# A change to a kernel

A Trainium2 kernel in raw Bass. Each change is traced through the code before it is run; then its result is given, and at the end why.

## The inputs

From the reference program:

~~~python
D_MODEL = 1024
BATCH = 1
SEQ = 256
DEPTH = 1
DEC_BATCH = 8
DEC_SEQ = 8
PAST_LEN = 2048
PAGE_SIZE = 128
D_CONV = D_MODEL // 2
CONV_WIDTH = 3
D_POOL = D_MODEL // 2
POOL_WINDOWS = (2, 4, 8, 16)
N_POOL_GROUPS = len(POOL_WINDOWS)
POOL_GROUP = D_POOL // N_POOL_GROUPS
POOL_HIST = max(POOL_WINDOWS) - 1
D_IN_PROJ = 3 * D_CONV + D_POOL + 2 * D_MODEL
SPLITS = [D_CONV, 2 * D_CONV, 3 * D_CONV, 3 * D_CONV + D_POOL, 3 * D_CONV + D_POOL + D_MODEL]
N_EXPERTS = 32
TOP_K = 4
D_EXPERT = D_MODEL
SWIGLU_LIMIT = 7.0
SWIGLU_ALPHA = 1.702
MOE_BLOCK = 128
LN_EPS = 1e-5
DEEPNORM_ALPHA = (2 * DEPTH) ** 0.25
DEEPNORM_BETA = (8 * DEPTH) ** -0.25
kernel_name = "hybrid_conv_pool_moe_decode_step"
_drawn_inputs = setup_inputs
def setup_inputs(seed: int = 0) -> dict:
    key = jax.random.key(seed)
    ks = jax.random.split(key, 26)
    def nrm(k, shape, scale):
        return jax.random.normal(k, shape, jnp.float32) * scale
    L, D, E, F = DEPTH, D_MODEL, N_EXPERTS, D_EXPERT
    return {
        "x_prompt": nrm(ks[0], (BATCH, SEQ, D), 1.0),
        "x_sample": nrm(ks[1], (DEC_BATCH, DEC_SEQ, D), 1.0),
        "c_prompt": nrm(ks[2], (BATCH, D), 1.0),
        "c_sample": nrm(ks[3], (DEC_BATCH, D), 1.0),
        "state_conv": nrm(ks[4], (L, DEC_BATCH, CONV_WIDTH - 1, D_CONV), 1.0),
        "state_pool": nrm(ks[5], (L, DEC_BATCH, POOL_HIST, D_POOL), 1.0),
        "w_ada": nrm(ks[6], (L, D, 6 * D), 0.5 * D ** -0.5),
        "b_ada": nrm(ks[7], (L, 6 * D), 0.02),
        "w_in": nrm(ks[8], (L, D, D_IN_PROJ), D ** -0.5),
        "conv_w": nrm(ks[9], (L, CONV_WIDTH, D_CONV), CONV_WIDTH ** -0.5),
        "w_out_a": nrm(ks[10], (L, D_CONV, D), D_CONV ** -0.5),
        "w_pool": nrm(ks[11], (L, N_POOL_GROUPS, POOL_GROUP, POOL_GROUP), POOL_GROUP ** -0.5),
        "ls_pool": 1.0 + nrm(ks[12], (L, D_POOL), 0.02),
        "w_out_b": nrm(ks[13], (L, D_POOL, D), D_POOL ** -0.5),
        "w_o": nrm(ks[14], (L, D, D), DEEPNORM_BETA * D ** -0.5),
        "ln1_g": 1.0 + nrm(ks[15], (L, D), 0.02),
        "ln1_b": nrm(ks[16], (L, D), 0.02),
        "w_router": nrm(ks[17], (L, D, E), D ** -0.5),
        "b_router": nrm(ks[18], (L, E), 0.01),
        "w_up": nrm(ks[19], (L, E, D, 2 * F), D ** -0.5),
        "b_up": nrm(ks[20], (L, E, 2 * F), 0.02),
        "w_down": nrm(ks[21], (L, E, F, D), DEEPNORM_BETA * F ** -0.5),
        "b_down": nrm(ks[22], (L, E, D), 0.02),
        "ln2_g": 1.0 + nrm(ks[23], (L, D), 0.02),
        "ln2_b": nrm(ks[24], (L, D), 0.02),
    }
def setup_inputs(seed=0):
    import zlib
    import numpy as np
    out = dict(_drawn_inputs(seed))
    spreads = {}
    factors = {'ls_pool': 33.834,
     'b_router': 26.016,
     'b_up': 26.596,
     'b_down': 42.538,
     'ln2_g': 24.454,
     'ln2_b': 23.958,
     'ln1_g': 2.679,
     'state_conv': 4.571,
     'ln1_b': 5.989}
    for name, (base, spread) in spreads.items():
        noise = np.random.default_rng([zlib.crc32(name.encode()), seed]).standard_normal(out[name].shape)
        drawn = base * np.exp(spread * noise) if base else spread * noise
        out[name] = __import__('jax').numpy.asarray(drawn.astype(out[name].dtype))
    for name, factor in factors.items():
        out[name] = (out[name] * factor).astype(out[name].dtype)
    return out
~~~

## The kernel

This version passes the check below. Parts that the changes do not touch are left out, as marked.

~~~python
from contextlib import ExitStack
import numpy as np
import concourse.bass as bass
from concourse import mybir
F32R = mybir.dt.float32r
F32 = mybir.dt.float32
BF16 = mybir.dt.bfloat16
I32 = mybir.dt.int32
U32 = mybir.dt.uint32
ALU = mybir.AluOpType
ACT = mybir.ActivationFunctionType
AX_X = mybir.AxisListType.X
P = 128
D = 1024
DC = 512
KC = D // P
NP_TOK = 256
NSEQ, TSEQ = 8, 8
NS_TOK = NSEQ * TSEQ
NT = NP_TOK + NS_TOK
ROWS = (P, P, NS_TOK)
NC_ROWS = 1 + NSEQ
HIST_C, HIST_P = 2, 15
WINDOWS = (2, 4, 8, 16)
E = 32
TOPK = 4
SLOTS = 64
MAXR = -(-NT // SLOTS)
NROUND = 64
LIMIT, SWISH = 7.0, 1.702
EPS = 1e-5
ALPHA = 2.0 ** 0.25
C_ID, C_MOD, C_ONE, C_IOTA, C_INV = 0, 128, 256, 257, 578
C_SEL = C_INV + 4 * HIST_P
C_SLOT = C_SEL + E
C_BF = C_SLOT + 4 * SLOTS + 1
BF_TRI, BF_TRI2, BF_ONE, BF_TRI1, BF_N = 0, 128, 256, 384, 416
C_N = C_BF + BF_N // 2
RING = 6
CH = 4096
UP_CHUNKS, DOWN_CHUNKS = 4, 4
EXPERT_CHUNKS = UP_CHUNKS + DOWN_CHUNKS
FRONT_CHUNKS = 24
ADA_N = ((0, 1, 2, 3), (7, 9, 11, 13), (15, 17, 19, 21))
IN_N = (4, 5, 6, 8, 10, 12, 14, 16)
OUTA_N, OUTB_N = 18, 20
O_N = (22, 23)
SPLIT_N = IN_N + (OUTA_N, OUTB_N)
FRONT_SLOT = (0, 1, 2, 3, 4, 5, 0, 1, 4, 1, 5, 1, 0, 1, 4, 1, 5, 1, 0, 1, 4, 1, 2, 0)
HIGH_SLOT = (2, 3)
ROW_SLOT = (5, 1)
EXPERT_SLOT = (3, 4, 2, 0, 5, 1)
IN_ORDER = (1, 2, 0, 3, 4, 5, 6, 7)
EARLY = ["c_T", "chan_T"] + [f"x_T{k}" for k in range(KC)] + ["ada0", "conv_hist_T", "mod_T", "pool_hist_T"]
STATES = ("state_cp", "state_cs", "state_pp", "state_ps")
PROJ = [f"proj{4 * m4 + j}" for m4 in IN_ORDER for j in range(4)]
PROJ[28:28] = [f"pool{g}" for g in range(4)] + list(STATES)
LATE = (
    [f"out_a{m}" for m in range(8)] + [f"out_b{m}" for m in range(8)]
    + ["o00", "o01", "o2", "o10", "o11", "v_T00", "v_T01", "logits0", "v_T20", "v_T21", "logits2", "v_T10", "v_T11",
       "logits1", "rank", "counts", "bounds", "table", "rank_T", "gate_T"]
)
FRONT = (
    [(name, n % 8) for n, name in enumerate(EARLY)]
    + [("ada1", 7), ("ada2", 7)]
    + [(name, (n + 6) % 7) for n, name in enumerate(PROJ)]
    + [(name, n % 8) for n, name in enumerate(LATE)]
)
FRONT.insert(FRONT.index(("o11", 4)) + 1, ("o12", 7))
B_UP, B_X, B_DOWN, B_T, B_XT, B_C = (0, 1), 4, 2, 3, 5, (6, 7)
PER_ROUND = [1, 1, 1, 2, 1, 2, 3, 3]
TILE_ORDER = (0, 2, 1)
LAST_PIECES = ((0, 512), (512, 768), (768, 1024))
PART_AT = ((0, 1, 2), (3, 4, 5), (6, 7, 7))
PARTS = tuple((t, q) for q in range(3) for t in TILE_ORDER)
RESTS = PARTS[:6]
GATHER = tuple((t, PART_AT[t][q], ROWS[t]) for t in (0, 1) for q in range(3)) + ((2, 6, P), (2, 7, NS_TOK))
def in_bank(bank):
    return [name for name, b in FRONT if b == bank]
def front_place(name):
    bank = dict(FRONT)[name]
    return bank, in_bank(bank).index(name)
def front_uses(bank):
    return len(in_bank(bank))
def program(nc, a, o):
    ctx = ExitStack()
    with ctx:
        def sb(name, shape, dt=F32):
            return ctx.enter_context(nc.sbuf_tensor(name, shape, dt))
        def sem(name):
            return ctx.enter_context(nc.semaphore(name))
        start = -(-nc.sbuf_base // 32) * 32
        ring = sb("ring", [P, RING, CH])
        front = sb("front", [P, 18720])
        hx = sb("hx", [P, 3, D])
        parts_home = sb("parts_home", [P, 4 * D])
        const = sb("const", [P, C_N])
        small = sb("small", [P, 700])
        table = sb("table", [1, 192], I32)
        top_index = sb("top_index", [P, 3, 8], U32)
        mod_rows = nc.dram_tensor("mod_rows", [NC_ROWS, 6 * D], F32)
        bank = [ctx.enter_context(nc.psum_tensor(f"bank{b}", [P, 512], F32)) for b in range(8)]
        def region(t, at, *shape):
            n = int(np.prod(shape))
            v = t[:, at:at + n]
            if len(shape) == 2:
                return v.rearrange("p (a b) -> p a b", a=shape[0])
            if len(shape) == 3:
                return v.rearrange("p (a b c) -> p a b c", a=shape[0], b=shape[1])
            return v
        ident = const[:, C_ID:C_ID + P]
        iota = const[:, C_IOTA:C_IOTA + NT]
        rank_of_slot = const[:, C_IOTA + 1:C_IOTA + 1 + NT]
# ... lines 114 to 156 left out
        V = region(front, 0, 3, D)
# ... lines 158 to 165 left out
        S = region(front, 6472, 3 * SLOTS // 2).bitcast(BF16).rearrange("p (t s) -> p t s", t=3)
# ... lines 167 to 171 left out
        sig = region(front, 9316, 2, 256)
        act_rows = region(front, 9828, 512)
        act_T = region(front, 10340, 4, P)
        x_T = region(front, 10852, 4, P)
        route_parts = region(front, 7632, NT).bitcast(BF16)
# ... lines 177 to 179 left out
        Y = region(front, 14180, 6, 512)
# ... lines 181 to 196 left out
        L = region(front, 17272, 3, E)
# ... lines 198 to 208 left out
        base_f = region(front, 17870, NROUND)
        bank_full = [sem(f"bank_full{b}") for b in range(8)]
        bank_free = [sem(f"bank_free{b}") for b in range(8)]
        chunk_landed = [sem(f"chunk_landed{s}") for s in range(RING)]
# ... lines 213 to 251 left out
        u_prompt_ready = sem("u_prompt_ready")
        u_sample_ready = sem("u_sample_ready")
        ones_ready = sem("ones_ready")
        sqrt_ready = sem("sqrt_ready")
        scale2_landed = [sem("scale2_prompt_landed"), sem("scale2_sample_landed")]
        sqrt_table = sem("sqrt_table")
        rstd_ready = sem("rstd_ready")
        row_normed = sem("row_normed")
        o2_moved = sem("o2_moved")
        norm1_again = sem("norm1_again")
        h_step = sem("h_step")
        h_ready = sem("h_ready")
        exp_ready = sem("exp_ready")
        mask_ready = sem("mask_ready")
        rounds_ready = sem("rounds_ready")
        passed_ready = sem("passed_ready")
        table_ready = sem("table_ready")
        parts_step = sem("parts_step")
        b_down_landed = sem("b_down_landed")
        softmax_ready = sem("softmax_ready")
        S_first_ready = sem("S_first_ready")
        rank_rows_ready = sem("rank_rows_ready")
        cleared = sem("cleared")
        sums_cleared = sem("sums_cleared")
        gate_high_ready = sem("gate_high_ready")
        sel_ready = sem("sel_ready")
        S_ready = sem("S_ready")
        route_ready = sem("route_ready")
        onehot_ready = sem("onehot_ready")
        x_rows_ready = sem("x_rows_ready")
        xT_ready = sem("xT_ready")
        glu_ready = sem("glu_ready")
        sig_ready = sem("sig_ready")
        act_ready = sem("act_ready")
        actT_ready = sem("actT_ready")
        O_high_ready = sem("O_high_ready")
        O_low_ready = sem("O_low_ready")
        y_ready = sem("y_ready")
        sum_step = sem("sum_step")
        pairs_ready = sem("pairs_ready")
        y_stored = sem("y_stored")
        block = ctx.enter_context(nc.Block())
        def front_slot(n):
            return FRONT_SLOT[n]
        def in_slot(n):
            return [m for m in range(n + 1) if front_slot(m) == front_slot(n)]
        def landed_by(n):
            return 16 * len([m for m in in_slot(n) if m != IN_N[0]])
        def last_in_slot(s):
            return max(n for n in range(FRONT_CHUNKS) if front_slot(n) == s)
        def expert_chunk_at(c):
            if c < UP_CHUNKS:
                return ring[:, EXPERT_SLOT[c], :]
            s, half = divmod(c - UP_CHUNKS, 2)
            return ring[:, EXPERT_SLOT[UP_CHUNKS + s], half * 2048:(half + 1) * 2048]
        def last_result(n):
            if n in (3, 13, 21):
                return f"ada{(3, 13, 21).index(n)}"
            if n in IN_N:
                return f"proj{4 * IN_ORDER[IN_N.index(n)] + 3}"
            return {OUTA_N: "out_a7", OUTB_N: "out_b7", O_N[1]: "o12"}.get(n)
        def wait_chunk_read(eng, n):
            if last_result(n) is None:
                eng.wait_ge(chunk_used[front_slot(n)], len([m for m in in_slot(n) if last_result(m) is None]))
            else:
                wait_full(eng, last_result(n))
        LAST_PROJ = f"proj{4 * IN_ORDER[7] + 3}"
        def wait_full(eng, name):
            b, n = front_place(name)
            eng.wait_ge(bank_full[b], n + 1)
            return bank[b]
        def wait_read(eng, name):
            b, n = front_place(name)
            eng.wait_ge(bank_free[b], n + 1)
        @block.sync
        def _(sp):
            w_ada = a["w_ada"][0].rearrange("(k p) n -> p k n", p=P)
            w_in = a["w_in"][0].rearrange("(k p) n -> p k n", p=P)
            def front_chunk(n, src, shape):
                s = front_slot(n)
                if n == O_N[0]:
                    wait_full(sp, "out_a7")
                if len(in_slot(n)) > 1:
                    wait_chunk_read(sp, in_slot(n)[-2])
                dst = ring[:, s, :].rearrange("p (a b) -> p a b", a=shape[0])
                sp.dma_start(dst, src).then_inc(chunk_landed[s], 16)
            def ada_chunk(third, i):
                front_chunk(ADA_N[third][i], w_ada[:, 2 * i:2 * i + 2, third * 2048:(third + 1) * 2048], (2, 2048))
            def in_chunk(i):
                m = IN_ORDER[i]
                front_chunk(IN_N[i], w_in[:, :, m * 512:(m + 1) * 512], (8, 512))
            def x_rows_in():
                sp.dma_start(hx[:, 0:2, :], a["x_prompt"][0].rearrange("(t p) d -> p t d", p=P)).then_inc(x_landed, 16)
                sp.dma_start(hx[0:NS_TOK, 2, :], a["x_sample"].rearrange("s t d -> (s t) d")).then_inc(x_landed, 16)
            def store_mod(n):
                wait_read(sp, f"ada{n}")
                for q in range(4):
                    sp.dma_start(mod_rows[:, n * 2048 + q * 512:n * 2048 + (q + 1) * 512],
                                 mod[32 * q:32 * q + NC_ROWS, n, :]).then_inc(mod_stored, 16)
# ... lines 351 to 383 left out
            def o_chunk(i):
                front_chunk(O_N[i], a["w_o"][0, i * 512:(i + 1) * 512, :].rearrange("(k p) n -> p k n", p=P), (4, D))
# ... lines 386 to 389 left out
            def prompt_rows(at, to, landed):
                sp.dma_start(ring[:, ROW_SLOT[0], at - 2 * D:to - 2 * D], mod_rows[0, at:to].partition_broadcast(P)).then_inc(landed, 16)
            def sample_rows(at, to, landed):
                for s in range(NSEQ):
                    sp.dma_start(ring[TSEQ * s:TSEQ * (s + 1), ROW_SLOT[1], at - 2 * D:to - 2 * D],
                                 mod_rows[1 + s, at:to].partition_broadcast(TSEQ)).then_inc(landed, 16)
# ... lines 396 to 406 left out
            def expert_chunk(c, e):
                if c < UP_CHUNKS:
                    src = a["w_up"][0].rearrange("e (k p b) m -> p e k (b m)", k=UP_CHUNKS, p=P)[:, e, c]
                else:
                    src = a["w_down"][0].rearrange("e (m p b) n -> p e m (b n)", m=DOWN_CHUNKS, p=P)[:, e, c - UP_CHUNKS]
                sp.dma_start(expert_chunk_at(c), src).then_inc(expert_landed[c], 16)
            for c in range(EXPERT_CHUNKS):
                s = EXPERT_SLOT[c if c < UP_CHUNKS else UP_CHUNKS + (c - UP_CHUNKS) // 2]
                if s in ROW_SLOT:
                    sp.wait_ge(v_ready, 6)
                elif s == HIGH_SLOT[1]:
                    wait_full(sp, "out_b7")
                else:
                    wait_chunk_read(sp, last_in_slot(s))
                expert_chunk(c, 0)
            sp.wait_ge(table_ready, 1)
            ends_with = {UP_CHUNKS - 1: B_UP[1], EXPERT_CHUNKS - 1: B_DOWN}
            def store_outputs():
                outs = (o["y_p"][0, 0:P], o["y_p"][0, P:2 * P])
                for t in range(2):
                    sp.wait_ge(y_ready, t + 1)
                    sp.dma_start(outs[t], out_rows[:, t, :]).then_inc(y_stored, 16)
                sp.wait_ge(y_ready, 3)
                y_s = o["y_s"].rearrange("s t d -> (s t) d")
                for h in range(2):
                    sp.dma_start(y_s[:, h * 512:(h + 1) * 512], out_rows[NS_TOK * h:NS_TOK * (h + 1), 2, 0:512]).then_inc(y_stored, 16)
                sp.wait_ge(y_stored, 16 * 4)
            with sp.Fori(1, E) as e:
                rounds_done = sp.value_load(table[0:1, bass.ds(e + 127, 1)], min_val=1, max_val=52)
                for c in range(EXPERT_CHUNKS):
                    if c in ends_with:
                        sp.wait_ge(bank_full[ends_with[c]], rounds_done + front_uses(ends_with[c]))
                    else:
                        sp.wait_ge(expert_used[c], rounds_done)
                    expert_chunk(c, e)
            store_outputs()
        @block.gpsimd
        def _(pool):
            pool.dma_start(w_pool, a["w_pool"][0].rearrange("g c d -> c g d")).then_inc(pool_w_landed, 16)
            def low_of_weights(i):
                slot = front_slot(SPLIT_N[i])
                for q in range(4):
                    pool.wait_ge(w_high_ready, 4 * (i - 1) + q + 1)
                    part = slice(q * 1024, (q + 1) * 1024)
                    pool.tensor_tensor(ring_parts[:, slot, part], ring[:, slot, part],
                                       ring_parts[:, HIGH_SLOT[i % 2], part].bitcast(F32), ALU.subtract).then_inc(w_low_ready, 1)
# ... lines 453 to 468 left out
            for n, q in enumerate((1, 2, 2)):
                rows, parts = b_up_rows[32 * q:32 * q + E, :], b_up_parts[32 * q:32 * q + E, :]
                pool.wait_ge(b_up_copied, (1, 1, 3)[n])
                if n == 0:
                    pool.wait_ge(w_low_ready, 36)
                else:
                    pool.wait_ge(b_up_sub, n + 1)
                pool.tensor_tensor(rows, rows, parts, ALU.subtract).then_inc(b_up_sub, 1)
# ... lines 477 to 483 left out
            pool.memset(onehot_T[:, :].bitcast(F32), 0.0).then_inc(cleared, 1)
            pool.wait_ge(bank_full[B_X], front_uses(B_X) + 1)
            pool.wait_ge(route_ready, 1)
            pool.wait_ge(O_low_ready, 2)
# ... lines 488 to 511 left out
            pool.wait_ge(out_stored, 16 * 4)
        @block.tensor
        def _(pe):
            mm = nc.tensor.matmul
            def take(name):
                b, n = front_place(name)
                if n:
                    pe.wait_ge(bank_free[b], n)
                return bank[b]
            def done(name, ins):
                ins.then_inc(bank_full[front_place(name)[0]], 1)
            def chunk(n):
                s = front_slot(n)
                pe.wait_ge(chunk_landed[s], landed_by(n))
                return ring[:, s, :]
# ... lines 527 to 529 left out
            for k in range(KC):
                last = nc.tensor.transpose(ps[:, k * NC_ROWS:(k + 1) * NC_ROWS], c_rows[0:NC_ROWS, k * P:(k + 1) * P],
                                           ident[0:NC_ROWS, 0:NC_ROWS])
            done("c_T", last)
            ps = take("chan_T")
            done("chan_T", nc.tensor.transpose(ps[:, 0:16], chan_rows[0:16, :], ident[0:16, 0:16]))
            def ada(third, i):
                ps = take(f"ada{third}") if i == 0 else bank[front_place(f"ada{third}")[0]]
                if i == 0:
                    n = 5 if third == 0 else 4
                    mm(ps[:, :], mod_sel[0:n, :], b_ada_rows[0:n, third, :], start=True, stop=False)
                w = chunk(ADA_N[third][i]).rearrange("p (a b) -> p a b", a=2)
# ... lines 542 to 546 left out
                if i < 3:
                    last.then_inc(chunk_used[front_slot(ADA_N[third][i])], 1)
                else:
                    done(f"ada{third}", last)
            pe.wait_ge(x_landed, 32)
            for k in range(KC):
                ps = take(f"x_T{k}")
                for t in range(3):
                    r = ROWS[t]
                    last = nc.tensor.transpose(ps[:, t * P:t * P + r], hx[0:r, t, k * P:(k + 1) * P], ident[0:r, 0:r])
                done(f"x_T{k}", last)
            wait_read(pe, "c_T")
# ... lines 559 to 562 left out
            def hist(name, src, r):
                ps = take(name)
                for blk in range(4):
                    last = nc.tensor.transpose(ps[:, blk * r:(blk + 1) * r], src[0:r, blk * P:(blk + 1) * P], ident[0:r, 0:r])
                done(name, last)
            hist("conv_hist_T", conv_hist, 16)
            wait_read(pe, "ada0")
            ps = take("mod_T")
            for blk in range(4):
                last = nc.tensor.transpose(ps[:, blk * P:(blk + 1) * P], mod[:, 0, blk * P:(blk + 1) * P], ident)
            done("mod_T", last)
            hist("pool_hist_T", pool_hist, 120)
# ... lines 575 to 592 left out
                def pass_over(j, w, u, k, start=False, stop=False):
                    return mm(blocks[j][:, 0:NT], w[:, k, j * P:(j + 1) * P], u[:, k, :], start=start, stop=stop)
# ... lines 595 to 612 left out
            def pool_and_states():
# ... lines 614 to 623 left out
                for name, r, piece in pieces:
                    ps = take(name)
                    for b in range(4):
                        last = nc.tensor.transpose(ps[0:r, b * P:(b + 1) * P], piece(b), ident)
                    done(name, last)
            proj_plain(IN_ORDER[0])
# ... lines 630 to 652 left out
            def o_prompt(t, pieces):
                for i, (at, to) in enumerate(pieces):
                    ps = take(f"o{t}{i}")
                    for k in range(KC):
                        if t == 0 and i == 0:
                            wait_read(pe, f"out_b{k}")
                        last = mm(ps[:, 0:to - at], ga_T[:, k, t * P:(t + 1) * P], wo[k // 4][:, k % 4, at:to],
                                  start=k == 0, stop=k == KC - 1)
                        if t == 1 and to == D and k == 3:
                            last.then_inc(chunk_used[front_slot(O_N[0])], 1)
                    done(f"o{t}{i}", last)
# ... lines 664 to 671 left out
            def v_transposes(t):
                r = ROWS[t]
                for half in range(2):
                    pe.wait_ge(v_ready, 2 * TILE_ORDER.index(t) + half + 1)
                    ps = take(f"v_T{t}{half}")
                    for i in range(4):
                        k = 4 * half + i
                        last = nc.tensor.transpose(ps[:, i * P:i * P + r], V[0:r, t, k * P:(k + 1) * P], ident[0:r, 0:r])
                    done(f"v_T{t}{half}", last)
            def logits(t):
                ps = take(f"logits{t}")
                for k in range(KC):
                    if k % 4 == 0:
                        wait_read(pe, f"v_T{t}{k // 4}")
                    last = mm(ps[0:ROWS[t], 0:E], v_T[:, k, t * P:t * P + ROWS[t]], w_router[:, k, :],
                              start=k == 0, stop=k == KC - 1)
                done(f"logits{t}", last)
# ... lines 689 to 692 left out
            def gather(n, x_rows_read):
                pe.wait_ge(S_ready, n)
                pe.wait_ge(v_part_ready, len(PARTS))
                pe.wait_ge(x_rows_ready, x_rows_read)
                for i, (t, at, r) in enumerate(GATHER):
                    for h in range(2):
                        last = mm(bank[B_X][64 * h:64 * h + 64, :], S[0:r, t, :], v_parts[0:r, at, h * 512:(h + 1) * 512],
                                  start=i == 0, stop=i == len(GATHER) - 1)
                last.then_inc(bank_full[B_X], 1)
            def x_transposes(n, xT_read=None):
                pe.wait_ge(x_rows_ready, n + 1)
                if xT_read is not None:
                    pe.wait_ge(xT_ready, xT_read)
                for q in range(4):
                    last = nc.tensor.transpose(bank[B_XT][:, q * P:(q + 1) * P],
                                               x_rows.rearrange("r (k p b) -> r k b p", k=2, b=2)[:, q // 2, q % 2, :], ident)
                last.then_inc(bank_full[B_XT], 1)
            pe.wait_ge(tables_landed, 16)
            pe.wait_ge(mask_ready, 3)
            ps = take("rank")
            for t in range(3):
                for i in range(t + 1):
                    lhs = ones if i < t else tri if t < 2 else tri_twice
                    last = mm(ps[:, t * E:(t + 1) * E], lhs[0:ROWS[i], :], mask[0:ROWS[i], i, :], start=i == 0, stop=i == t)
            done("rank", last)
# ... lines 718 to 721 left out
            def route_transposes(name, i):
                ps = take(name)
                for t in range(3):
                    r = ROWS[t]
                    last = nc.tensor.transpose(ps[:, t * P:t * P + r], route_rows[0:r, i, t, :], ident[0:r, 0:r])
                done(name, last)
            def first_gather(t):
                for h in range(2):
                    last = mm(bank[B_X][64 * h:64 * h + 64, :], S_first[0:ROWS[t], t, :], V[0:ROWS[t], t, h * 512:(h + 1) * 512],
                              start=t == 0, stop=t == 2)
                return last
# ... lines 733 to 743 left out
            done("table", mm(ps[0:1, 2 * NROUND:2 * NROUND + E], rounds[0:E, :], tri_incl[0:E, :], start=True, stop=True))
            first_gather(2).then_inc(bank_full[B_X], 1)
            pe.wait_ge(table_ready, 1)
            G = pe.value_load(table[0:1, 159:160], min_val=1, max_val=52)
# ... lines 748 to 753 left out
            def token_rows(n):
                pe.wait_ge(route_ready, 1)
                for i, b in ((0, B_T), (1, B_XT)):
                    mm(bank[b][:, 0:NT], up_sel[0:3 * E, :], route_parts.rearrange("p (i t) -> p i t", i=2)[0:3 * E, i, :],
                       start=True, stop=True).then_inc(bank_full[b], 1)
            def combine(n, t):
                if t == 0:
                    pe.wait_ge(onehot_ready, n + 1)
                for h in range(2):
                    b = B_C[h]
                    if t == 0:
                        pe.wait_ge(O_low_ready, 2 * n + h + 1)
                    pe.wait_ge(bank_free[b], front_uses(b) + PER_ROUND[b] * n + t)
                    mm(bank[b][:, :], onehot_T[:, t * P:(t + 1) * P], O_parts[:, h, :], start=True, stop=True).then_inc(bank_full[b], 1)
            pe.wait_ge(b_up_copied, 4)
            for b in (B_T, B_DOWN):
                wait_read(pe, in_bank(b)[-1])
            with pe.Fori(0, G) as g:
                e = pe.value_load(table[0:1, bass.ds(g, 1)], min_val=0, max_val=E - 1)
                for j in range(2):
                    b = B_UP[j]
                    pe.wait_ge(bank_free[b], g + front_uses(b))
                    if j == 0:
                        pe.wait_ge(sel_ready, g + 1)
                    for h in range(2):
                        at = j * 512 + h * 256
                        mm(bank[b][64 * h:64 * h + 64, :], up_sel[:, 0:SLOTS],
                           b_up_parts.rearrange("p (g m) -> p g m", g=2)[:, :, at:at + 256], start=True, stop=False)
                def up(c, b, j):
                    w = expert_chunk_at(c)[:, b * 2048:(b + 1) * 2048].rearrange("p (g m) -> p g m", g=2)
                    for h in range(2):
                        at = j * 512 + h * 256
                        last = mm(bank[B_UP[j]][64 * h:64 * h + 64, :], x_T[:, (c % 2) * 2 + b, 64 * (c // 2):64 * (c // 2) + 64],
                                  w[:, :, at:at + 256], start=False, stop=c == UP_CHUNKS - 1 and b == 1)
                    return last
                pe.wait_ge(xT_ready, g + 1)
                for c in range(UP_CHUNKS - 1):
                    pe.wait_ge(expert_landed[c], e * 16 + 16)
                    for b in range(2):
                        up(c, b, 0)
                        last = up(c, b, 1)
                    last.then_inc(expert_used[c], 1)
                    if c < 2:
                        combine(g, c)
                    if c == 0:
                        token_rows(g)
                c = UP_CHUNKS - 1
                pe.wait_ge(expert_landed[c], e * 16 + 16)
                for j in range(2):
                    for b in range(2):
                        last = up(c, b, j)
                    last.then_inc(bank_full[B_UP[j]], 1)
                gather(g + 1, x_rows_read=g + 1)
                combine(g, 2)
                pe.wait_ge(act_ready, 2 * g + 2)
                for q in range(4):
                    last = nc.tensor.transpose(bank[B_T][:, q * P:(q + 1) * P], act_rows[:, q * P:(q + 1) * P], ident)
                last.then_inc(bank_full[B_T], 1)
                x_transposes(g + 1, xT_read=g + 1)
                pe.wait_ge(actT_ready, g + 1)
                for m in range(DOWN_CHUNKS):
                    j, hh = divmod(m, 2)
                    pe.wait_ge(expert_landed[UP_CHUNKS + m], e * 16 + 16)
                    for b in range(2):
                        for h in range(2):
                            last = mm(bank[B_DOWN][64 * h:64 * h + 64, :], act_T[:, 2 * j + b, 64 * hh:64 * hh + 64],
                                      expert_chunk_at(UP_CHUNKS + m)[:, b * 1024 + h * 512:b * 1024 + (h + 1) * 512],
                                      start=m == 0 and b == 0, stop=m == DOWN_CHUNKS - 1 and b == 1)
                    if m < DOWN_CHUNKS - 1:
                        last.then_inc(expert_used[UP_CHUNKS + m], 1)
                last.then_inc(bank_full[B_DOWN], 1)
            for t in range(2):
                combine(G, t)
            pe.wait_ge(bank_free[B_C[0]], front_uses(B_C[0]) + PER_ROUND[B_C[0]] * G + 2)
            for h in range(2):
                last = mm(bank[B_C[0]][NS_TOK * h:NS_TOK * (h + 1), :], onehot_T[:, 2 * P:NT].bitcast(F32),
                          O_parts[:, h, :].bitcast(F32), start=True, stop=True)
            last.then_inc(bank_full[B_C[0]], 1)
        @block.scalar
        def _(act):
            AF = nc.scalar.activation
            def free(name, ins):
                ins.then_inc(bank_free[front_place(name)[0]], 1)
            ps = wait_full(act, "c_T")
            AF(sg_c, ps[:, 0:KC * NC_ROWS].rearrange("p (k b) -> p k b", k=KC), ACT.Sigmoid).then_inc(c_sig_ready, 1)
            def high_of_u(k):
                act.wait_ge(u_prompt_ready, k + 1)
                act.wait_ge(u_sample_ready, k + 1)
                AF(u_high[:, k, :], u_T[:, k, :], ACT.Copy).then_inc(u_high_ready, 1)
            def split_high(i):
                n = SPLIT_N[i]
                s = front_slot(n)
                if i <= 2:
                    wait_chunk_read(act, HIGH_SLOT[i % 2])
                act.wait_ge(chunk_landed[s], landed_by(n))
                for q in range(4):
                    part = slice(q * 1024, (q + 1) * 1024)
                    AF(ring_parts[:, HIGH_SLOT[i % 2], part], ring[:, s, part], ACT.Copy).then_inc(w_high_ready, 1)
            for k in range(KC):
                ps = wait_full(act, f"x_T{k}")
                free(f"x_T{k}", AF(u_T[:, k, :], ps[:, 0:NT], ACT.Copy))
            wait_read(act, "mod_T")
            for k in range(KC):
# ... lines 857 to 862 left out
            def mod_copy(third):
                ps = wait_full(act, f"ada{third}")
                free(f"ada{third}", AF(mod[:, third, :], ps[:, :], ACT.Copy))
            split_high(1)
            for i, m4 in enumerate(IN_ORDER):
                for m in range(4 * m4, 4 * m4 + 4):
                    ps = wait_full(act, f"proj{m}")
                    if m4 == 0:
                        free(f"proj{m}", AF(b_T[:, m, :], ps[:, 0:NT], ACT.Copy))
                    elif m4 == 1:
                        free(f"proj{m}", AF(c_T[:, m - 4, :], ps[:, 0:NT], ACT.Copy))
                    elif m4 >= 4:
                        dst = ga_T if m < 24 else gb_T
                        free(f"proj{m}", AF(dst[:, (m - 16) % 8, :], ps[:, 0:NT], ACT.Sigmoid))
                if i + 2 < 10:
# ... lines 878 to 880 left out
                if i == 6:
                    for n, (name, r) in enumerate(zip(STATES, (2, 16, 15, 120))):
                        ps = wait_full(act, name)
                        free(name, AF(state_rows[0:r, n, :], ps[0:r, :], ACT.Copy))
                    wait_full(act, "pool3")
                    for k in range(4):
                        act.wait_ge(conv_ready, k + 1)
                        AF(y_parts[0][0][:, k, :], y_in_T[:, k, :], ACT.Copy).then_inc(y_high_ready, 1)
                    for k in range(4):
                        wait_read(act, f"pool{k}")
                        AF(y_parts[1][0][:, k, :], yg_T[:, k, :], ACT.Copy).then_inc(y_high_ready, 1)
            act.wait_ge(bias_landed, 48)
            act.wait_ge(b_up_sub, 1)
            AF(b_up_parts[0:3 * E, :], b_up_rows[0:3 * E, :], ACT.Copy).then_inc(b_up_copied, 1)
            for n, q in enumerate((1, 2, 2)):
                act.wait_ge(b_up_sub, n + 2)
                AF(b_up_parts[32 * q:32 * q + E, :], b_up_rows[32 * q:32 * q + E, :], ACT.Copy).then_inc(b_up_copied, 1)
            def root(n, r):
                if n:
                    act.wait_ge(row_normed, n)
                act.wait_ge(var_ready, n + 1)
                AF(rstd[0:r, :], aggr[0:r, 1:2], ACT.Sqrt).then_inc(sqrt_ready, 1)
            def norm_row(n, row):
                r = row.shape[0]
                act.wait_ge(rstd_ready, n + 1)
                AF(row, row, ACT.Identity, bias=shift[0:r, :], scale=rstd[0:r, :]).then_inc(row_normed, 1)
            def vT_copy(t):
                r = ROWS[t]
                for half in range(2):
                    ps = wait_full(act, f"v_T{t}{half}")[:, :].rearrange("p (k t) -> p k t", k=4)
                    free(f"v_T{t}{half}", AF(v_T[:, 4 * half:4 * half + 4, t * P:t * P + r], ps[:, :, 0:r], ACT.Copy))
            def part_of_v(t, q):
                r = ROWS[t]
                if q:
                    act.wait_ge(v_rest_ready, RESTS.index((t, q - 1)) + 1)
                else:
                    act.wait_ge(v_ready, 2 * TILE_ORDER.index(t) + 2)
                if (t, q) == (2, 1):
                    AF(v_parts[NS_TOK:P, PART_AT[t][0], :], V[0:r, t, :], ACT.Copy)
                AF(v_parts[0:r, PART_AT[t][q], :], V[0:r, t, :], ACT.Copy).then_inc(v_part_ready, 1)
            root(0, P)
            norm_row(0, hx[:, 0, :])
            ps = wait_full(act, "o2")
            act.wait_ge(row_normed, 1)
            AF(ln_rows[0:NS_TOK, 512:], ps[64:P, :], ACT.Copy).then_inc(o2_moved, 1)
            root(1, NS_TOK)
            norm_row(1, hx[0:NS_TOK, 2, :])
            act.wait_ge(tables_landed, 16)
            zero = iota[:, 0:1]
            AF(Y[:, 1:6, :], zero.unsqueeze(2).to_broadcast([P, 5, 512]), ACT.Copy).then_inc(sums_cleared, 1)
            vT_copy(0)
            root(2, P)
            vT_copy(2)
            vT_copy(1)
            norm_row(2, hx[:, 1, :])
            AF(Y[:, 0, :], zero.to_broadcast([P, 512]), ACT.Copy).then_inc(sums_cleared, 1)
            def high_of_result(src):
                for h in range(2):
                    rows = slice(64 * h, 64 * h + 64)
                    AF(O_parts[rows, h, :], src[rows, :], ACT.Copy).then_inc(O_high_ready, 1)
            act.wait_ge(b_down_landed, 64)
            high_of_result(b_down_raw)
            act.wait_ge(logit_ready, 3)
            AF(gate[:, :, :], eq[:, :, :], ACT.Exp).then_inc(exp_ready, 1)
            act.wait_ge(mod_stored, 16 * 8)
            for t, q in PARTS[:3]:
                part_of_v(t, q)
            def x_copy(n):
                act.wait_ge(bank_full[B_X], front_uses(B_X) + n + 1)
                AF(x_rows[:, :], bank[B_X][:, :], ACT.Copy).then_inc(x_rows_ready, 1)
            def xT_copy(n):
                act.wait_ge(bank_full[B_XT], front_uses(B_XT) + 2 * n + 1)
                AF(x_T[:, :, :], bank[B_XT][:, :].rearrange("p (q s) -> p q s", q=4), ACT.Copy).then_inc(xT_ready, 1)
            def route_copy(name, i):
                ps = wait_full(act, name)
                free(name, AF(route_T[:, i, :], ps[:, 0:NT], ACT.Copy))
            x_copy(0)
            ps = wait_full(act, "gate_T")
            act.wait_ge(cleared, 1)
            AF(onehot_T[:, 0:NT], ps[:, 0:NT], ACT.Copy).then_inc(gate_high_ready, 1)
            xT_copy(0)
            route_copy("gate_T", 1)
            route_copy("rank_T", 0)
            for t, q in PARTS[3:]:
                part_of_v(t, q)
            act.wait_ge(table_ready, 1)
            G = act.value_load(table[0:1, 159:160], min_val=1, max_val=52)
            with act.Fori(0, G) as g:
                for j in range(2):
                    act.wait_ge(glu_ready, 2 * g + j + 1)
                    AF(sig[:, j, :], glu[:, j, :], ACT.Sigmoid, scale=SWISH).then_inc(sig_ready, 1)
                x_copy(g + 1)
                act.wait_ge(bank_full[B_T], front_uses(B_T) + 2 * g + 2)
                AF(act_T[:, :, :], bank[B_T][:, :].rearrange("p (q s) -> p q s", q=4), ACT.Copy).then_inc(actT_ready, 1)
                xT_copy(g + 1)
                act.wait_ge(bank_full[B_DOWN], g + front_uses(B_DOWN) + 1)
                high_of_result(bank[B_DOWN])
            act.wait_ge(tables_landed, 16)
            AF(rstd, const[:, C_ONE:C_ONE + 1], ACT.Sqrt).then_inc(sqrt_table, 1)
            act.wait_ge(sqrt_table, 1)
            act.wait_ge(tail_landed, 16 * (1 + NSEQ))
            act.wait_ge(h_ready, 3)
            AF(tail_rows[NS_TOK:P, D:D + 512], tail_rows[0:NS_TOK, D + 512:2 * D], ACT.Copy).then_inc(pairs_ready, 1)
            act.wait_ge(norm2_landed, 32)
            for i in range(2):
                at = (2 + i) * D
                AF(norm2_pairs[0:NS_TOK, i, :], tail_rows[0:NS_TOK, at:at + 512], ACT.Copy).then_inc(pairs_ready, 1)
                AF(norm2_pairs[NS_TOK:P, i, :], tail_rows[NS_TOK:P, at + 512:at + D], ACT.Copy).then_inc(pairs_ready, 1)
            def last_root(n, r):
                act.wait_ge(var_ready, n + 1)
                AF(rstd[0:r, :], aggr[0:r, 1:2], ACT.Sqrt).then_inc(sqrt_ready, 1)
            last_root(3, P)
            last_root(4, P)
            last_root(5, NS_TOK)
        @block.vector
        def _(dve):
            v = nc.vector
            steps = [0]
            origin = [0]
            step_sem = [dve_step]
            def step(ins):
                steps[0] += 1
                ins.then_inc(step_sem[0], 1)
                dve.wait_ge(step_sem[0], origin[0] + steps[0])
            def signal(ins, sem, value):
                ins.then_inc(sem, 1)
                dve.wait_ge(sem, value)
            def free(name, ins):
                b, n = front_place(name)
                signal(ins, bank_free[b], n + 1)
            TS, TT, STT = v.tensor_scalar, v.tensor_tensor, v.scalar_tensor_tensor
# ... lines 1012 to 1035 left out
            for k in range(KC):
                dve.wait_ge(u_high_ready, k + 1)
                if k < KC - 1:
                    dve.wait_ge(u_read, k + 1)
                else:
                    wait_full(dve, f"proj{4 * IN_ORDER[0] + 3}")
                signal(TT(u_low[:, k, :], u_T[:, k, :], u_high[:, k, :].bitcast(F32), ALU.subtract), u_low_ready, k + 1)
# ... lines 1043 to 1087 left out
            def gain_and_offset(i):
                dve.wait_ge(scale2_landed[i], (16, 16 * NSEQ)[i])
                vec, r = rows_of(2 * i), (P, NS_TOK)[i]
                tmp = ab_rows[0:r, :]
                step(STT(tmp, vec[:, 2, :], 1.0, ring[0:r, ROW_SLOT[1], 3 * D:], ALU.add, ALU.mult))
                step(TT(vec[:, 1, :], vec[:, 1, :], tmp, ALU.add))
                step(STT(vec[:, 2, :], vec[:, 2, :], 1.0, ring[0:r, ROW_SLOT[0], 3 * D:], ALU.add, ALU.mult))
# ... lines 1095 to 1104 left out
            def normalise(r, meanwhile=lambda: None, of=stats):
                step(v.bn_aggr(aggr[0:r, :], of[0:r, :]))
                normed[0] += 1
                signal(TS(aggr[0:r, 1:2], aggr[0:r, 1:2], EPS, None, ALU.add), var_ready, normed[0])
                meanwhile()
                dve.wait_ge(sqrt_ready, normed[0])
                step(v.reciprocal(rstd[0:r, :], rstd[0:r, :]))
                step(STT(rstd2[0:r, :], rstd[0:r, :], rstd[0:r, :], aggr[0:r, 1:2], ALU.mult, ALU.mult))
                step(TS(rstd2[0:r, :], rstd2[0:r, :], -0.5, 1.5, ALU.mult, ALU.add))
                step(TT(rstd[0:r, :], rstd[0:r, :], rstd2[0:r, :], ALU.mult))
            def shift_for_act(r):
                signal(STT(shift[0:r, :], aggr[0:r, 0:1], -1.0, rstd[0:r, :], ALU.mult, ALU.mult), rstd_ready, normed[0])
            def residual(t, h):
# ... lines 1118 to 1122 left out
                elif h == 0:
                    ps = wait_full(dve, "o2")
                    free("o2", TT(gated_o, ps[0:r, :], gate1, ALU.mult))
                else:
                    dve.wait_ge(o2_moved, 1)
                    step(TT(gated_o, gated_o, gate1, ALU.mult))
                step(STT(hx[0:r, t, half], hx[0:r, t, half], ALPHA, gated_o, ALU.mult, ALU.add))
                step(v.bn_stats(stats[0:r, 6 * h:6 * h + 6], hx[0:r, t, half]))
            def v_rows(t):
                i, r, vec = TILE_ORDER.index(t), ROWS[t], rows_of(t)
                row = V[0:r, t, :]
                normalise(r, meanwhile=lambda: step(STT(row, hx[0:r, t, :], aggr[0:r, 0:1], vec[:, 2, :], ALU.subtract, ALU.mult)),
                          of=quarter_stats if t == 1 else stats)
                for h in range(2):
                    half = slice(h * 512, (h + 1) * 512)
                    signal(STT(row[:, half], row[:, half], rstd[0:r, :], vec[:, 1, half], ALU.mult, ALU.add), v_ready, 2 * i + h + 1)
                shift_for_act(r)
# ... lines 1140 to 1161 left out
            def below_top(i, t):
                signal(TT(eq[:, t, :], L[:, t, :], top[:, t, 0:1].to_broadcast([P, E]), ALU.subtract), logit_ready, i + 1)
# ... lines 1164 to 1181 left out
            def one_hots(n, e, base):
                slots = rank_of_slot[:, bass.ds(base, SLOTS)].unsqueeze(1).to_broadcast([P, 3, SLOTS])
                signal(TT(S, slots, by_slot(rank[:, :, bass.ds(e, 1)]), ALU.is_equal), S_ready, n)
            def select_bias(n, e):
                signal(v.tensor_copy(up_sel, sel3[:, bass.ds(e, 1)].to_broadcast([P, P])), sel_ready, n + 1)
# ... lines 1187 to 1193 left out
            for i in range(2, MAXR):
                ins = STT(rounds[0:E, :], count[0:E, :], float(i * SLOTS), rounds[0:E, :], ALU.is_gt, ALU.add)
                step(ins) if i < MAXR - 1 else signal(ins, rounds_ready, 1)
            dve.wait_ge(exp_ready, 1)
            step(TT(gate, gate, mask, ALU.mult))
# ... lines 1199 to 1205 left out
            def low_of_result(n, src):
                for h in range(2):
                    rows, other = slice(64 * h, 64 * h + 64), slice(64 - 64 * h, 128 - 64 * h)
                    dve.wait_ge(O_high_ready, 2 * n + h + 1)
                    signal(TT(O_parts[other, h, :], src[rows, :], O_parts[rows, h, :].bitcast(F32), ALU.subtract), O_low_ready,
                           2 * n + h + 1)
# ... lines 1212 to 1224 left out
            for at in (32, 96):
                low, raw = onehot_T[at:at + E, 0:NT], route_T[at:at + E, 1, :]
                high = onehot_T[at:at + E, 0:NT].bitcast(F32)
                step(TT(low, raw, high, ALU.subtract)) if at == 32 else signal(TT(low, raw, high, ALU.subtract), onehot_ready, 1)
            parts = route_parts.rearrange("p (i t) -> p i t", i=2)
            step(v.tensor_copy(parts[0:3 * E, :, :], route_T[0:3 * E, :, :]))
# ... lines 1231 to 1236 left out
            G = dve.value_load(table[0:1, 159:160], min_val=E, max_val=52)
            final = dve.value_load(table[0:1, 160:161], min_val=E - 1, max_val=51)
            def add_up(n, t):
                for h in range(2):
                    b, r = B_C[h], ROWS[t]
                    value = front_uses(b) + PER_ROUND[b] * n + t + 1
                    dve.wait_ge(bank_full[b], value)
                    signal(TT(Y[0:r, 2 * t + h, :], Y[0:r, 2 * t + h, :], bank[b][0:r, :], ALU.add), bank_free[b], value)
            dve.wait_ge(sums_cleared, 2)
            before = steps[0]
            PER_LOOP = 4
            sums = [0]
            def sum_up(ins):
                sums[0] += 1
                signal(ins, sum_step, sums[0])
            gate2 = lambda t: tail_rows[0:ROWS[t], (t // 2) * D:(t // 2 + 1) * D]
            def gate_and_add_h(t):
                r = ROWS[t]
                rows = Y[0:r, 2 * t:2 * t + 2, :].rearrange("p h d -> p (h d)")
                sum_up(TT(rows, rows, gate2(t), ALU.mult))
                if t < 2:
                    sum_up(TT(rows, rows, hx[0:r, t, :], ALU.add))
                else:
                    for h in (1, 0):
                        sum_up(TT(Y[r * h:r * h + r, 4, :], Y[0:r, 4 + h, :], hx[0:r, 2, h * 512:(h + 1) * 512], ALU.add))
            def round_work(g, after_sum=lambda t: None):
                steps[0] = 0
                origin[0] = g * PER_LOOP + before
                e = dve.value_load(table[0:1, bass.ds(g + 1, 1)], min_val=0, max_val=E - 1)
                now = dve.value_load(table[0:1, bass.ds(g + NROUND, 1)], min_val=0, max_val=(MAXR - 1) * SLOTS)
                base = dve.value_load(table[0:1, bass.ds(g + NROUND + 1, 1)], min_val=0, max_val=(MAXR - 1) * SLOTS)
                dve.wait_ge(bank_full[B_X], g + front_uses(B_X) + 1)
                one_hots(g + 1, e, base)
                def clamp(j):
                    b = B_UP[j]
                    dve.wait_ge(bank_full[b], g + front_uses(b) + 1)
                    signal(TS(glu[:, j, :], bank[b][:, 0:256], LIMIT, None, ALU.min), glu_ready, 2 * g + j + 1)
                    signal(TS(lin[:, j, :], bank[b][:, 256:512], -LIMIT, LIMIT, ALU.max, ALU.min), bank_free[b],
                           g + front_uses(b) + 1)
                    step(STT(lin[:, j, :], lin[:, j, :], 1.0, glu[:, j, :], ALU.add, ALU.mult))
                def activate(j):
                    dve.wait_ge(sig_ready, 2 * g + j + 1)
                    in_rows = lambda t: t[:, j, :].rearrange("r (p b) -> r p b", b=2)
                    by_row = act_rows[:, j * 256:(j + 1) * 256].rearrange("r (b p) -> r p b", b=2)
                    signal(STT(by_row, in_rows(lin), slot_gate, in_rows(sig), ALU.mult, ALU.mult), act_ready, 2 * g + j + 1)
                add_up(g, 0)
                after_sum(0)
                dve.wait_ge(bank_full[B_T], g * 2 + front_uses(B_T) + 1)
                step(TT(hot, bank[B_T][:, 0:NT], slot_of_row[:, bass.ds(now, 1)].to_broadcast([P, NT]), ALU.is_equal))
                dve.wait_ge(bank_full[B_XT], g * 2 + front_uses(B_XT) + 2)
                step(STT(weighed, bank[B_XT][:, 0:NT], 1.0, hot, ALU.mult, ALU.mult, accum_out=slot_gate))
                add_up(g, 1)
                after_sum(1)
                clamp(0)
                activate(0)
                clamp(1)
                activate(1)
                select_bias(g + 1, e)
                add_up(g, 2)
                signal(v.tensor_copy(onehot_T[:, 0:NT], hot), onehot_ready, g + 2)
                after_sum(2)
                assert steps[0] == PER_LOOP
            round_work(0)
            with dve.Fori(1, final) as g:
                low_of_result(g, bank[B_DOWN])
                round_work(g)
            low_of_result(final, bank[B_DOWN])
            dve.wait_ge(tail_landed, 16 * (1 + NSEQ))
            dve.wait_ge(h_ready, 3)
            round_work(final, after_sum=gate_and_add_h)
            steps[0], origin[0], step_sem[0] = 0, 0, tail_step
            dve.wait_ge(bank_full[B_X], G + front_uses(B_X) + 1)
            low_of_result(G, bank[B_DOWN])
            def gated(t, h):
                b = B_C[h]
                value = G * PER_ROUND[b] + (front_uses(b) + t + 1)
                dve.wait_ge(bank_full[b], value)
                gates = gate2(t)[:, h * 512:(h + 1) * 512] if t < 2 else tail_rows[:, D:D + 512]
                signal(TT(share[:, h, :], bank[b][:, :], gates, ALU.mult), bank_free[b], value)
            for t in range(2):
                row = out_rows[:, t, :]
                for h in range(2):
                    gated(t, h)
# ... lines 1320 to 1333 left out
            def center_pair():
                step(v.tensor_copy(aggr[upper, 0:1], aggr[lower, 0:1]))
                step(STT(pair, pair, aggr[:, 0:1], norm2_pairs[:, 0, :], ALU.subtract, ALU.mult))
# ... lines 1337 to 1339 left out
INPUTS = ["x_prompt", "x_sample", "c_prompt", "c_sample", "state_conv", "state_pool", "w_ada", "b_ada", "w_in",
          "conv_w", "w_out_a", "w_pool", "ls_pool", "w_out_b", "w_o", "ln1_g", "ln1_b", "w_router", "b_router",
          "w_up", "b_up", "w_down", "b_down", "ln2_g", "ln2_b"]
OUTPUTS = {"y_p": (1, NP_TOK, D), "y_s": (NSEQ, TSEQ, D), "conv_p": (1, 1, HIST_C, DC), "pool_p": (1, 1, HIST_P, DC),
           "conv_s": (1, NSEQ, HIST_C, DC), "pool_s": (1, NSEQ, HIST_P, DC)}
def constants():
# ... lines 1346 to 1361 left out
    h[:, BF_TRI2:BF_TRI2 + P] = np.tile(h[:, BF_TRI:BF_TRI + NS_TOK], 2)
# ... lines 1363 to 1366 left out
def kernel(**inputs):
    import concourse.bacc as bacc
    from concourse.bass_utils import run_bass_kernel_spmd
    nc = bacc.Bacc("TRN2", target_bir_lowering=False, num_devices=1)
    arrays = {f"in_{n}": np.ascontiguousarray(inputs[n]) for n in INPUTS}
    arrays["in_const"] = constants()
    a = {n: nc.dram_tensor(f"in_{n}", arrays[f"in_{n}"].shape, F32, kind="ExternalInput").ap() for n in INPUTS + ["const"]}
    o = {n: nc.dram_tensor(f"out_{n}", shape, F32, kind="ExternalOutput").ap() for n, shape in OUTPUTS.items()}
    program(nc, a, o)
    r = run_bass_kernel_spmd(nc, [arrays], core_ids=[0]).results[0]
    return tuple(r[f"out_{n}"] for n in OUTPUTS)
~~~

## The check

Each version is built for the chip and then run in the instruction-level simulator with its race detector on. The run must end, and the outputs must be finite and agree with the reference within bounds. A version can fail by a data race, a semaphore race, a deadlock, NaN or inf, wrong values, a read of memory that it has not written, or a refusal by the build. The simulator fills memory that was never written with NaN and refuses most reads of bytes that still belong to an earlier tile.

## Change 1, to the kernel above

~~~diff
--- before.py
+++ after.py
@@ -68,6 +68,7 @@
 )
 FRONT.insert(FRONT.index(("o11", 4)) + 1, ("o12", 7))
 B_UP, B_X, B_DOWN, B_T, B_XT, B_C = (0, 1), 4, 2, 3, 5, (6, 7)
+B_ACT = (B_T, B_UP[1])
 PER_ROUND = [1, 1, 1, 2, 1, 2, 3, 3]
 TILE_ORDER = (0, 2, 1)
 LAST_PIECES = ((0, 512), (512, 768), (768, 1024))
@@ -284,6 +285,7 @@
         sig_ready = sem("sig_ready")
         act_ready = sem("act_ready")
         actT_ready = sem("actT_ready")
+        second_act_full = sem("second_act_full")
         O_high_ready = sem("O_high_ready")
         O_low_ready = sem("O_low_ready")
         y_ready = sem("y_ready")
@@ -804,15 +806,20 @@
                         last = up(c, b, j)
                     last.then_inc(bank_full[B_UP[j]], 1)
                 gather(g + 1, x_rows_read=g + 1)
+                def act_transposes(j):
+                    pe.wait_ge(act_ready, 2 * g + j + 1)
+                    for i in range(2):
+                        q = 2 * j + i
+                        last = nc.tensor.transpose(bank[B_ACT[j]][:, i * P:(i + 1) * P], act_rows[:, q * P:(q + 1) * P], ident)
+                    last.then_inc(bank_full[B_T] if j == 0 else second_act_full, 1)
+                act_transposes(0)
                 combine(g, 2)
-                pe.wait_ge(act_ready, 2 * g + 2)
-                for q in range(4):
-                    last = nc.tensor.transpose(bank[B_T][:, q * P:(q + 1) * P], act_rows[:, q * P:(q + 1) * P], ident)
-                last.then_inc(bank_full[B_T], 1)
+                act_transposes(1)
                 x_transposes(g + 1, xT_read=g + 1)
-                pe.wait_ge(actT_ready, g + 1)
                 for m in range(DOWN_CHUNKS):
                     j, hh = divmod(m, 2)
+                    if hh == 0:
+                        pe.wait_ge(actT_ready, 2 * g + j + 1)
                     pe.wait_ge(expert_landed[UP_CHUNKS + m], e * 16 + 16)
                     for b in range(2):
                         for h in range(2):
@@ -951,6 +958,9 @@
             def xT_copy(n):
                 act.wait_ge(bank_full[B_XT], front_uses(B_XT) + 2 * n + 1)
                 AF(x_T[:, :, :], bank[B_XT][:, :].rearrange("p (q s) -> p q s", q=4), ACT.Copy).then_inc(xT_ready, 1)
+            def actT_copy(j):
+                AF(act_T[:, 2 * j:2 * j + 2, :], bank[B_ACT[j]][:, 0:2 * P].rearrange("p (q s) -> p q s", q=2),
+                   ACT.Copy).then_inc(actT_ready, 1)
             def route_copy(name, i):
                 ps = wait_full(act, name)
                 free(name, AF(route_T[:, i, :], ps[:, 0:NT], ACT.Copy))
@@ -971,7 +981,9 @@
                     AF(sig[:, j, :], glu[:, j, :], ACT.Sigmoid, scale=SWISH).then_inc(sig_ready, 1)
                 x_copy(g + 1)
                 act.wait_ge(bank_full[B_T], front_uses(B_T) + 2 * g + 2)
-                AF(act_T[:, :, :], bank[B_T][:, :].rearrange("p (q s) -> p q s", q=4), ACT.Copy).then_inc(actT_ready, 1)
+                actT_copy(0)
+                act.wait_ge(second_act_full, g + 1)
+                actT_copy(1)
                 xT_copy(g + 1)
                 act.wait_ge(bank_full[B_DOWN], g + front_uses(B_DOWN) + 1)
                 high_of_result(bank[B_DOWN])
~~~

### Trace

1. Hunks in order.
 - `B_ACT = (B_T, B_UP[1])` names banks 3 and 1.
 - `second_act_full` is a new semaphore.
 - PE: four transposes into bank 3 become two into bank 3 and two into bank 1, both at columns 0:256. The first pair moves ahead of `combine(g, 2)`. The first increments `bank_full[3]`, the second `second_act_full`. The single wait on `actT_ready` becomes two, 2g+1 and 2g+2.
 - ACT: new `actT_copy(j)`, moving two blocks into `act_T[:, 2j:2j+2, :]`, with one `actT_ready` increment each.
 - ACT loop: the copy becomes two, with a wait on `second_act_full` at g+1 between them.

2. Indices. For j=0, q is 0 and 1, read from `act_rows` columns 0:256 and written to bank 3 columns 0:256. For j=1, q is 2 and 3, from columns 256:512 into bank 1 columns 0:256. The copy reads `[:, 0:2 * P]` as (2, 128) into slots 2j and 2j+1. Down uses `act_T[:, 2 * j + b, ...]` with j = m // 2, so m=0,1 need slots 0,1 and m=2,3 need slots 2,3. The wait at `hh == 0` is 2g+1 for m=0 and 2g+2 for m=2. Each wait covers exactly the slots read, so the data are those of the old layout.

3. Does PE read half-written `act_rows`? The first pair waits `act_ready >= 2g+1`, signalled by `activate(0)`, whose `by_row` is `act_rows[:, 0:256]`. While PE reads these, `activate(1)` writes 256:512, disjoint columns. In the next round `activate(0)` rewrites 0:256. It comes after `clamp(0)`, which waits `bank_full[0]` at g+1+front_uses+1. That is incremented by an up matmul of round g+1, later than both transpose pairs in PE order, and the skill's TensorE page says matmuls complete in program order. Ordered both ways.

4. Bank 3, trip g=0. `token_rows(0)` brings `bank_full[3]` to F+1. DVE waits `g * 2 + front_uses(B_T) + 1` and reads into `hot` under `step`, which waits for completion. `activate(0)` follows on DVE, so `act_ready` = 1 implies that this read is finished. The transposes bring the bank to F+2, the value for which ACT waits (`2 * g + 2`). Can F+3 arrive early? `token_rows(1)` comes after the m=2 wait on `actT_ready` of 2, which needs both ACT copies. At g=5 the same gives F+11, F+12 and a wait of 12 on `actT_ready`. The write of bank 3 in the next round therefore follows the ACT read, and no two increments can meet one wait.

5. Bank 1 is the new sharing. Is its up accumulation closed and read before the transpose lands? The up loop ends with `last.then_inc(bank_full[B_UP[j]], 1)` before `gather`. DVE then reads columns 0:256 into `glu` and 256:512 into `lin`, each through `signal`, which waits for the increment. Only then does `activate(1)` raise `act_ready` to 2g+2. `act_transposes(1)` waits for exactly that. So no DVE read of bank 1 overlaps the PE write, which matters because a collision goes by bank and quadrant, not by column.

6. Bank 1, other end. ACT reads it after `second_act_full >= g+1`. The next writer is the bias matmul of round g+1. Its own wait is `bank_free[1] >= g + 1 + front_uses`, which DVE met in round g before the ACT read, so that wait alone does not protect it. PE, however, passed `actT_ready >= 2g+2` at m=2 of round g, before starting round g+1, and that increment belongs to `actT_copy(1)`. The gap closes there. DVE does not touch bank 1 again until `bank_full[1]` rises in the next round. After the loop PE uses only banks 6 and 7.

7. Accumulate bits. Could the fp32 transposes disturb an open group? The bank 1 group is stopped at c=3, b=1, and the next bias matmuls carry `start=True` on rows 0:64 and 64:128. By the skill's PSUM page this clears the bank over all four quadrants, so the leftovers of the transpose are overwritten across all 512 columns. Bank 2's group starts later and shares neither bank.

8. Counts of other waiters. `bank_full[1]` still rises once per round, as the new pair uses `second_act_full`. The SP wait `rounds_done + front_uses(ends_with[c])` at c=3 still means that the up weights were read. `bank_full[3]` still rises by two. `actT_ready` now rises by two per round; its printed waits are only the two in the down loop.

9. Cycle hunt. PE at `act_transposes(0)` needs DVE past `activate(0)`. DVE before it needs `combine(g, 0)`, `token_rows(g)`, `combine(g, 1)`, and `bank_full[0]`, all issued earlier by PE, plus `sig_ready` 2g+1 from ACT, which needs only `glu_ready`. `S_ready` g+1 for `gather` is already raised at the start of DVE's round after the previous `bank_full[4]`.

10. Further along, does the delayed `combine(g, 2)` starve DVE? `add_up(g, 2)` stands after `activate(1)` and `select_bias`, so DVE can reach `act_ready` 2g+2 without it. `combine(g, 2)` itself needs `bank_free` from `add_up(g, 1)`, already past. ACT runs sigmoid 0, sigmoid 1, `x_copy(g+1)`, copy 0, copy 1, `xT_copy`. PE supplies gather, pair 0, pair 1, x transposes in that order before it waits on `actT_ready`. `x_transposes` needs `x_rows_ready` g+2, from the `x_copy` that precedes both copies. No cycle appears at g=0, a middle g, or the last.

11. Bank 5 under `x_transposes`: DVE's `weighed` read is complete before `act_ready` 2g+1, which PE has passed. The order holds.

12. `act_T` reuse. `actT_copy(0)` of round g+1 waits for `bank_full[3]` at 2(g+1)+2, whose increment follows every down matmul of round g on PE. In the tail, DVE's writes come after `low_of_result(G, ...)`, which waits for ACT's copies of the last down result, so those `act_T` reads are over.

13. `combine(g, 2)` now runs later: `O_parts` is rewritten by ACT after `bank_full[2]` of this round, and `onehot_T` after `add_up(g, 2)`. Both follow the combine.

14. Legality. TensorE writes PSUM with fp32 transposes of 128x128 inside one 2 KiB bank; ACT reads fp32 PSUM into SBUF at 256 elements per partition. `second_act_full` is one semaphore more; the complete total lies partly in omitted lines, but the printed ones stay below the 256 on the core, of which some are reserved. The wait values on PE are of the form `2 * g + j + 1`, already used on other engines.

15. Weighing: no fault was found. The riskiest access is ACT's read of bank 1 against the bias matmul of the next round, closed by `pe.wait_ge(actT_ready, 2 * g + j + 1)` at j=1. The forecast is a pass; the remaining doubt lies in omitted lines that might wait on `actT_ready`.

Verdict before the run: it passes the check (chance of passing: 93 in 100).

### Result

The version passed the check. It also gave the right result on a Trainium2 chip.

## Why change 1 passed

A near version failed with a data race:

~~~text
PsumBankConflict: PSUM bank conflict (core 0): Activation READ(bank3) and the earlier PE WRITE(bank3) both use PSUM bank 3, partitions 0-31, and nothing orders them: the earlier instruction is PE instruction #1257 and engine Activation is only synchronized with PE instructions through #1255.
Prior Instruction I-2001 :  PE Matmult out=[dt.float32@bank3_set+384:[[512, 128], [1, 128]]] in=[dt.float32@const_set:[[1135, 128], [1, 128]], dt.float32@front_set+10212:[[18720, 128], [1, 128]]] start_tensor_calc=True stop_tensor_calc=True is_transpose=True tile_size=(128, 128) tile_position=(0, 0)  update:S[bank_full3]++1
[cut]
~~~

From that version to this one (the hunks that bear on the fault; one other is left out):

~~~diff
--- before.py
+++ after.py
@@ -69,4 +69,5 @@
 FRONT.insert(FRONT.index(("o11", 4)) + 1, ("o12", 7))
 B_UP, B_X, B_DOWN, B_T, B_XT, B_C = (0, 1), 4, 2, 3, 5, (6, 7)
+B_ACT = (B_T, B_UP[1])
 PER_ROUND = [1, 1, 1, 2, 1, 2, 3, 3]
 TILE_ORDER = (0, 2, 1)
@@ -285,4 +286,5 @@
         act_ready = sem("act_ready")
         actT_ready = sem("actT_ready")
+        second_act_full = sem("second_act_full")
         O_high_ready = sem("O_high_ready")
         O_low_ready = sem("O_low_ready")
@@ -805,10 +807,13 @@
                     last.then_inc(bank_full[B_UP[j]], 1)
                 gather(g + 1, x_rows_read=g + 1)
+                def act_transposes(j):
+                    pe.wait_ge(act_ready, 2 * g + j + 1)
+                    for i in range(2):
+                        q = 2 * j + i
+                        last = nc.tensor.transpose(bank[B_ACT[j]][:, i * P:(i + 1) * P], act_rows[:, q * P:(q + 1) * P], ident)
+                    last.then_inc(bank_full[B_T] if j == 0 else second_act_full, 1)
+                act_transposes(0)
                 combine(g, 2)
-                pe.wait_ge(act_ready, 2 * g + 2)
-                for q in range(4):
-                    last = nc.tensor.transpose(bank[B_T][:, q * P:(q + 1) * P], act_rows[:, q * P:(q + 1) * P], ident)
-                    if q % 2:
-                        last.then_inc(bank_full[B_T], 1)
+                act_transposes(1)
                 x_transposes(g + 1, xT_read=g + 1)
                 for m in range(DOWN_CHUNKS):
@@ -954,4 +959,7 @@
                 act.wait_ge(bank_full[B_XT], front_uses(B_XT) + 2 * n + 1)
                 AF(x_T[:, :, :], bank[B_XT][:, :].rearrange("p (q s) -> p q s", q=4), ACT.Copy).then_inc(xT_ready, 1)
+            def actT_copy(j):
+                AF(act_T[:, 2 * j:2 * j + 2, :], bank[B_ACT[j]][:, 0:2 * P].rearrange("p (q s) -> p q s", q=2),
+                   ACT.Copy).then_inc(actT_ready, 1)
             def route_copy(name, i):
                 ps = wait_full(act, name)
@@ -973,8 +981,8 @@
                     AF(sig[:, j, :], glu[:, j, :], ACT.Sigmoid, scale=SWISH).then_inc(sig_ready, 1)
                 x_copy(g + 1)
-                for j in range(2):
-                    act.wait_ge(bank_full[B_T], front_uses(B_T) + 3 * g + j + 2)
-                    AF(act_T[:, 2 * j:2 * j + 2, :], bank[B_T][:, 256 * j:256 * j + 256].rearrange("p (q s) -> p q s", q=2),
-                       ACT.Copy).then_inc(actT_ready, 1)
+                act.wait_ge(bank_full[B_T], front_uses(B_T) + 2 * g + 2)
+                actT_copy(0)
+                act.wait_ge(second_act_full, g + 1)
+                actT_copy(1)
                 xT_copy(g + 1)
                 act.wait_ge(bank_full[B_DOWN], g + front_uses(B_DOWN) + 1)
~~~

The easiest place to break is ACT's read of the first transposed pair while PE goes on to the second. `B_ACT = (B_T, B_UP[1])` keeps it right. Pair 0 goes to bank 3 and raises `bank_full[B_T]`; pair 1 goes to bank 1 and raises `second_act_full`. After pair 0, PE writes bank 3 again only in `token_rows(g + 1)`, behind the m=2 wait for `actT_ready` of 2g+2, so both ACT copies are finished.

The near version put all four transposes in bank 3 and incremented after q=1 and q=3 (`if q % 2:`). ACT's j=0 copy could start after q=1. The message shows this: ACT is synchronized through PE #1255, while #1257 writes `bank3_set+384`, the q=3 block. #1255 is likely the q=1 transpose. Disjoint columns do not help: the PSUM skill page says two engines collide by bank × quadrant, and the message applies the same rule.

Borrowing bank 1 is safe at both ends. `act_ready` of 2g+2 follows both DVE reads in `clamp(1)`. The next bias matmul follows the m=2 wait, and its `start=True` clears the old bits.

The trace in hindsight. Steps 4 to 6 decided it: step 4 shows bank 3 reaching F+2 and not being written again until both ACT copies are done, and steps 5 and 6 close the two ends of bank 1. Step 4 closes the near version's conflict only implicitly, because it does not name pair 1 against ACT's bank 3 read; step 1 places that pair in bank 1. Step 12 rests partly on left-out buffer homes for the tail's writes, and step 14 on an unprinted part of the semaphore count. The pass, in the simulator and on the chip, leaves neither as a fault met by this version; the doubt about hidden `actT_ready` waits is settled likewise.

To carry over. When one hand-off of a PSUM bank between PE and ACT is split into two, check that PE's second write goes to another bank or to other quadrants, or waits for ACT's first read, since disjoint columns of one bank and quadrant still conflict. For a borrowed bank, check the last read before it and the next `start=True` write after it.
